# A change to a kernel

A Trainium2 kernel in Tile. Each change is traced through the code before it is run; then its result is given, and at the end why.

## The inputs

From the reference program:

~~~python
D_MODEL = 1024
BATCH = 1
SEQ = 256
DEPTH = 1
GRID_W = 64
N_MEM = 256
EPS = 1e-6
ATT_HEADS = 8
ATT_KV_HEADS = 2
ATT_HEAD_DIM = 64
ATT_WIDTH = ATT_HEADS * ATT_HEAD_DIM
KV_WIDTH = ATT_KV_HEADS * ATT_HEAD_DIM
ROPE_THETA = 10000.0
Q_BLOCK = 128
SGU_GROUPS = 4
SGU_WIDTH = 512
SGU_GROUP_CH = SGU_WIDTH // SGU_GROUPS
SGU_CHUNK = 128
IN_COLS = ATT_WIDTH + 2 * KV_WIDTH + 2 * SGU_WIDTH + 2 * D_MODEL
X_HEADS = 4
X_HEAD_DIM = 128
X_WIDTH = X_HEADS * X_HEAD_DIM
N_GROUPS = 4
EXPERTS_PER_GROUP = 4
N_EXPERTS = N_GROUPS * EXPERTS_PER_GROUP
TOP_K = 2
D_EXPERT = 512
DEPTH_2 = 2
N_MIXERS = 2
SB_HEADS = 16
SB_HEAD_DIM = D_MODEL // SB_HEADS
RET_HEADS = 8
RET_QK_DIM = D_MODEL // RET_HEADS
RET_V_DIM = 2 * RET_QK_DIM
RET_CHUNK = 128
ROPE_BASE = 10000.0
N_EXPERTS_2 = 16
EXPERTS_PER_GROUP_2 = N_EXPERTS_2 // N_GROUPS
D_EXPERT_2 = D_MODEL // 2
N_SB = (DEPTH_2 + 1) // 2
N_RET = DEPTH_2 // 2
DEEPNORM_ALPHA = (2 * DEPTH_2) ** 0.25
LN_EPS = 1e-5
def setup_inputs(seed=0):
    out = dict(first_inputs(seed))
    for name, value in second_inputs(seed + 1).items():
        if name != "x":
            out[name + "_2"] = value
    return out
def setup_inputs(seed=0):
    import zlib
    import numpy as np
    out = dict(_drawn_inputs(seed))
    spreads = {}
    factors = {'b_rg': 2.683, 'ret_gn_g_2': 8.0, 'router_b_2': 8.0}
    for name, (base, spread) in spreads.items():
        noise = np.random.default_rng([zlib.crc32(name.encode()), seed]).standard_normal(out[name].shape)
        drawn = base * np.exp(spread * noise) if base else spread * noise
        out[name] = __import__('jax').numpy.asarray(drawn.astype(out[name].dtype))
    for name, factor in factors.items():
        out[name] = (out[name] * factor).astype(out[name].dtype)
    return out
~~~

## The kernel

This version passes the check below. Parts that the changes do not touch are left out, as marked.

~~~python
from contextlib import ExitStack
import numpy as np
import concourse.bass as bass
from concourse import mybir
F32 = mybir.dt.float32
F32R = mybir.dt.float32r
I32 = mybir.dt.int32
AF = mybir.ActivationFunctionType
ALU = mybir.AluOpType
AX = mybir.AxisListType.X
PSUM = bass.MemoryType.PSUM
P = 128
D = 1024
EPS = 1e-6
# ... lines 15 to 44 stand in the diff
        t = self.k.b8(f"w{i}")
        self.k.nc.sync.dma_start(t[:], self.units[i][0])
        self.tiles.append(t)
    def fill(self, n, end=None):
        while len(self.tiles) - self.done < n and len(self.tiles) < (end or len(self.units)):
            self.load()
    def pop(self, ada):
        i = self.of[ada].pop(0)
        while len(self.tiles) <= i:
# ... lines 54 to 60 stand in the diff
        t = self.tiles[i]
        self.tiles[i] = None
        return t[:].rearrange("p (a b) -> p a b", a=4)
    def _split(self, i, h):
        k = self.k
        w = self.tiles[i][:, h * 1024 : (h + 1) * 1024]
        if h:
            self.tiles[i] = None
        hl = k.b8(f"hl{i}", F32R)
        wh, wl = hl[:, 0:1024], hl[:, 1024:2048]
        k.nc.scalar.copy(wh, w)
        k.nc.vector.tensor_sub(wl, w, wh.bitcast(F32))
        self.ready[i, h] = hl
    def split_ahead(self, n, h0=0):
        for j, i in enumerate(self.of[False][: n + 1]):
            if i >= len(self.tiles) or self.units[i][1] == "m":
                return
            for h in range(2):
                if n > 0:
                    if (i, h) not in self.ready:
                        self._split(i, h)
                    n -= 1
    def halves(self):
        i = self.pop(False)
        assert self.units[i][1] == "d", (i, self.units[i])
        for h in range(2):
            if (i, h) not in self.ready:
# ... lines 88 to 90 left out
            else:
                if (i, 1) not in self.ready:
                    self._split(i, 1)
                self.split_ahead(DEPTH - 1)
            yield self.ready.pop((i, h))
class Kernel:
    def __init__(self, ctx, tc, ap, dbg=None, stop=None):
        self.tc, self.nc, self.ap, self.dbg, self.stop = tc, tc.nc, ap, dbg, stop
# ... lines 99 to 105 stand in the diff
        self.auxp = mk("aux", 4, space=PSUM)
        self.n = 0
    def nm(self, s):
        self.n += 1
        return f"{s}_{self.n}"
    def b8(self, name, dt=F32, shape=(P, 2048)):
        return self.p8.tile(list(shape), dt, tag="b8", name=self.nm(name))
    def b4(self, name, dt=F32, shape=(P, 1024)):
        return self.p4.tile(list(shape), dt, tag="b4", name=self.nm(name))
    def b2(self, name, dt=F32, shape=(P, 512)):
        return self.p2.tile(list(shape), dt, tag="b2", name=self.nm(name))
    def sm(self, name, shape, dt=F32, tag=None, bufs=None):
        w = int(np.prod(shape[1:]))
        w = 1 << (w - 1).bit_length()
        if tag is None:
            tag, bufs = f"s{w}", bufs or (12 if w <= 32 else 3)
        return self.ps_.tile(list(shape), dt, tag=tag, name=self.nm(name), bufs=bufs or 2)
    def keep(self, name, shape, dt=F32):
        return self.pc.tile(list(shape), dt, tag=name, name=name)
    def mm(self, name="mm"):
        return self.mmp.tile([P, 512], F32, tag="mm", name=self.nm(name))
    def aux(self, name="ax"):
        return self.auxp.tile([P, 512], F32, tag="ax", name=self.nm(name))
    def dump(self, name, ap):
        if self.dbg is not None and name in self.dbg:
            self.nc.gpsimd.dma_start(self.dbg[name], ap)
    def cst(self, a, n=1):
        return self.C[:, a : a + n]
    def vec(self, a, n=1):
        return self.V[:, a : a + n]
    def tables(self, name):
        self.tc.keep_in_program_order(self.nc.scalar.preload_act_table_set(name))
# ... lines 138 to 150 left out
    def stats(self, x, name, st=None):
# ... lines 152 to 165 left out
    def rms(self, x, name, st=None):
        nc = self.nc
        mv = self.stats(x, name, st)
        ms = self.sm(name + "q", [P, 2])
# ... lines 170 to 172 left out
    def normed(self, x, name, st=None, out=None):
        nc = self.nc
        r = self.rms(x, name, st)
        xn = self.b8(name + "n") if out is None else out
        for t in range(2):
            nc.vector.tensor_scalar(xn[:, t * D : (t + 1) * D], x[:, t * D : (t + 1) * D], r[:, t : t + 1], None, ALU.mult)
        return xn
# ... lines 180 to 182 left out
    def trans(self, src, name, nk, scale=None, shift=None, parts=True, full=False):
        nc = self.nc
        H = L = Y = None
        if parts:
            H = self.b8(name + "H", F32R, (P, nk, 256)) if nk > 4 else self.b4(name + "H", F32R, (P, nk, 256))
            L = self.b8(name + "L", F32R, (P, nk, 256)) if nk > 4 else self.b4(name + "L", F32R, (P, nk, 256))
        if full:
            Y = self.b8(name + "Y", F32, (P, nk, 256))
# ... lines 191 to 217 left out
        for _ in gen:
# ... lines 219 to 222 left out
    def dense(self, H, L, nu, evac, k0=0, nk4=4, ncol=512, ps=None, begin=True, end=True):
# ... lines 224 to 227 left out
        for u in range(nu):
            for h, hl in enumerate(self.S.halves()):
# ... lines 230 to 232 left out
                first, last = begin and u == 0 and h == 0, end and u == nu - 1 and h == 1
# ... lines 234 to 244 left out
    def denseT(self, H, L, nu, evac):
        nc = self.nc
        ps = [self.mm("dt") for _ in range(4)]
        for u in range(nu):
            for h, hl in enumerate(self.S.halves()):
                wh = hl[:, :1024].rearrange("p (a b) -> p a b", a=2)
                wl = hl[:, 1024:].rearrange("p (a b) -> p a b", a=2)
                del hl
                first, last = u == 0 and h == 0, u == nu - 1 and h == 1
                for j in range(4):
                    o = ps[j][:, :256]
                    cs = slice(j * P, (j + 1) * P)
                    for c in range(2):
                        k = u * 4 + h * 2 + c
                        nc.tensor.matmul(o, wh[:, c, cs], H[:, k, :], start=(first and c == 0), stop=False)
                        nc.tensor.matmul(o, wh[:, c, cs], L[:, k, :], start=False, stop=False)
                        nc.tensor.matmul(o, wl[:, c, cs], H[:, k, :], start=False, stop=(last and c == 1))
                    if last:
                        evac(j, o)
                yield
    def setup(self):
        nc = self.nc
        self.C = self.keep("cst", [P, NCST])
        self.V = self.keep("vec", [P, NVEC])
        self.rows = self.keep("rows", [32, 512])
        self.x = self.b8("x")
        nc.sync.dma_start(self.x[:, :D], self.ap["x"][:P])
        nc.scalar.dma_start(self.x[:, D:], self.ap["x"][P:])
        nc.scalar.dma_start(self.V[:], self.ap["vec"])
# ... lines 274 to 279 stand in the diff
        m = self.sm(name + "m", [P, 2])
        nc.vector.tensor_reduce(m[:], s3, AX, ALU.max)
        nc.vector.tensor_scalar(m[:], m[:], -scale, None, ALU.mult)
        e = self.b2(name + "e")
        s = self.sm(name + "s", [P, 2])
        for i in range(2):
            nc.scalar.activation(e[:, i * 256 : (i + 1) * 256], ps[:, i * 256 : (i + 1) * 256], AF.Exp, bias=m[:, i : i + 1], scale=scale, accum_out=s[:, i : i + 1])
        r = self.sm(name + "r", [P, 2])
        nc.vector.reciprocal(r[:], s[:])
        for i in range(2):
            nc.vector.tensor_scalar(e[:, i * 256 : (i + 1) * 256], e[:, i * 256 : (i + 1) * 256], r[:, i : i + 1], None, ALU.mult)
        return e
    def probT(self, e, name):
        nc = self.nc
        ps = self.aux(name)
        for kt in range(2):
            for qt in range(2):
                nc.tensor.transpose(ps[:, (kt * 2 + qt) * P : (kt * 2 + qt + 1) * P], e[:, qt * 256 + kt * P : qt * 256 + (kt + 1) * P], self.ident)
        pt = self.b2(name + "T")
        nc.vector.tensor_copy(pt[:], ps[:])
        return pt
    def block1(self):
# ... lines 302 to 306 left out
        hH, hL, _ = self.T(lambda t, k: xn[:, t * D + k * P : t * D + (k + 1) * P], "h", 8, scale=lambda k: self.vec(V_GMIX + k))
# ... lines 308 to 342 left out
        for i, (h0, nh) in enumerate(((0, 8), (8, 2))):
            src = qk[:, :, h0 * 64 : (h0 + nh) * 64].rearrange("p t (h d) -> p t h d", d=64)
            dst = qr[:, :, h0 * 64 : (h0 + nh) * 64].rearrange("p t (h d) -> p t h d", d=64)
            for t in range(2):
                xe, xo = src[:, t, :, 0:32], src[:, t, :, 32:64]
# ... lines 348 to 359 left out
            def f(t, ps):
                nc.scalar.activation(uv[:, i, t, :], ps[:], AF.Gelu_apprx_tanh)
# ... lines 362 to 382 left out
            def f(t, ps):
                nc.scalar.activation(sig[i][:, t * D + n * 512 : t * D + (n + 1) * 512], ps[:], AF.Tanh, scale=0.5)
# ... lines 385 to 389 left out
        fill = gates()
# ... lines 391 to 422 left out
        sH, sL, _ = self.T(lambda t, k: yg[:, t * 512 + k * P : t * 512 + (k + 1) * P], "sg", 4)
        del vm, yg, uv
        def ev_y(i, n):
            def f(t, ps):
                o = sig[i][:, t * D + n * 512 : t * D + (n + 1) * 512]
                nc.vector.scalar_tensor_tensor(o, o, 1.0, ps[:], ALU.add, ALU.mult)
                if i == 1:
                    a = sig[0][:, t * D + n * 512 : t * D + (n + 1) * 512]
                    nc.gpsimd.tensor_add(a, a, o)
# ... lines 432 to 435 left out
        gH, gL, _ = self.T(lambda t, k: mn[:, t * D + k * P : t * D + (k + 1) * P], "g", 8, scale=lambda k: self.vec(V_GMEM + k))
# ... lines 437 to 439 left out
        mH, mL, _ = self.T(lambda t, k: m[:, t * D + k * P : t * D + (k + 1) * P], "m", 8, scale=0.5)
# ... lines 441 to 443 left out
            def f(t, ps):
                o = x[:, t * D + n * 512 : t * D + (n + 1) * 512]
                nc.vector.tensor_add(o, o, ps[:])
                self.part_stats(x, st, t, n)
            return f
        st = self.new_stats("xc")
# ... lines 450 to 461 left out
        cH, cL, _ = self.T(lambda t, k: xn[:, t * D + k * P : t * D + (k + 1) * P], "c", 8, scale=lambda k: self.vec(V_GCROSS + k))
# ... lines 463 to 476 left out
        fill = self.dense(gH, gL, 2, ev_cv)
# ... lines 478 to 484 left out
        for h in range(4):
            pt = pts.pop(0)
# ... lines 487 to 492 left out
        st = self.new_stats("xm")
# ... lines 494 to 501 left out
        st = self.sm("sgs", [P, 2, 6])
# ... lines 503 to 536 left out
        self.ada, self.ada_open = {}, []
# ... lines 538 to 553 left out
    def ada_post(self):
        nc = self.nc
        while self.ada_open:
            a, n, ps = self.ada_open.pop(0)
            tT = self.ada[a]
            part = self.b2("part")
            nc.scalar.copy(part[:], ps[:])
            del ps
            if n < 4:
                pt = self.aux("adt")
                for j in range(4):
                    nc.tensor.matmul(pt[:, j : j + 1], part[:, j * P : (j + 1) * P], self.cst(C_SELA), start=True, stop=True)
                b = self.vec(V_ADAB + a * 16 + n * 4, 4)
                o = tT[:, n * 4 : n * 4 + 4]
                if n < 2:
                    nc.vector.tensor_add(o, pt[:, :4], b)
                else:
                    nc.vector.scalar_tensor_tensor(o, pt[:, :4], 1.0, b, ALU.add, ALU.add)
                if n == 3:
                    if a:
                        q = self.sm("cmb", [P, 8])
                        nc.vector.tensor_mul(q[:], self.vec(V_LNB + 8 * (a - 1), 8), tT[:, 8:16])
                        nc.vector.tensor_add(tT[:, 0:8], tT[:, 0:8], q[:])
                    nc.vector.tensor_mul(tT[:, 8:16], tT[:, 8:16], self.vec(V_LNG + 8 * (a - 1) if a else V_GF, 8))
            else:
                pg = self.aux("adg")
                nc.tensor.matmul(pg[:32, :], self.sel(R_ADAG + 2 * a + n - 4), part[:], start=True, stop=True)
                nc.vector.tensor_add(self.rows[:], self.rows[:], pg[:32, :])
    def sel(self, r):
        return self.C[:, C_SELW + 31 - r : C_SELW + 63 - r]
    def row_tile(self, r, add=0.0):
# ... lines 585 to 596 left out
        for _ in range(n):
# ... lines 598 to 606 left out
    def first_max(self, L, n, key, name):
# ... lines 608 to 610 left out
        oh = self.sm(name + "o", [P, 2, n])
# ... lines 612 to 617 left out
    def route(self, lg, first):
# ... lines 619 to 624 left out
        else:
            el = lg[:, :, 0:16]
            m = self.sm("lm", [P, 2])
            nc.vector.tensor_reduce(m[:], el, AX, ALU.max)
# ... lines 629 to 632 left out
            nc.vector.tensor_reduce(s[:], pr[:], AX, ALU.add)
# ... lines 634 to 641 left out
            nc.vector.tensor_reduce(gs[:].rearrange("p t g -> p (t g)"), sums[:], AX, ALU.max)
            goh, _ = self.first_max(gs[:], 4, key4, "g")
        off = self.sm("of", [P, 2, 4])
        nc.vector.tensor_scalar(off[:], goh[:], BIG, -BIG, ALU.mult, ALU.add)
        ml = self.sm("ml", [P, 2, 16])
        for t in range(2):
            e3 = el[:, t].rearrange("p (g e) -> p g e", e=4)
            m3 = ml[:, t].rearrange("p (g e) -> p g e", e=4)
            nc.vector.tensor_mul(m3, e3, goh[:, t].unsqueeze(2).to_broadcast([P, 4, 4]))
            nc.vector.tensor_add(m3, m3, off[:, t].unsqueeze(2).to_broadcast([P, 4, 4]))
# ... lines 652 to 658 stand in the diff
        nc.vector.tensor_sub(w2[:], m2[:], m1[:])
        nc.scalar.activation(w2[:], w2[:], AF.Exp)
        w1 = self.sm("w1", [P, 2])
        nc.vector.tensor_scalar(w1[:], w2[:], 1.0, None, ALU.add)
        nc.vector.reciprocal(w1[:], w1[:])
        if first:
# ... lines 665 to 668 left out
            nc.vector.tensor_reduce(gv[:], ge[:], AX, ALU.add)
            nc.vector.reciprocal(gv[:], gv[:])
            nc.vector.tensor_mul(w1[:], w1[:], gv[:])
        nc.vector.tensor_mul(w2[:], w2[:], w1[:])
        cb = self.sm("cb", [P, 2, 16])
        tp = self.sm("ct", [P, 2, 16])
        nc.vector.tensor_mul(cb[:], o1[:], bc(w1, 16))
# ... lines 676 to 793 stand in the diff
                    pc = B["pc"]
                    nc.tensor.matmul(pc[:], PT[:, t * P : (t + 1) * P], yh[:], start=True, stop=False)
                    nc.tensor.matmul(pc[:], PT[:, t * P : (t + 1) * P], yl[:], start=False, stop=True)
                    a = x[:, t * D + n * 512 : t * D + (n + 1) * 512]
# ... lines 798 to 875 stand in the diff
        va = self.sm(name + "v", [P, 2])
        nc.vector.tensor_scalar(va[:], mv[:, :, 1], LN_EPS, None, ALU.add)
        rs = self.rsqrt(va[:], 2, name)
        for t in range(2):
            o = x[:, t * D : (t + 1) * D]
            nc.vector.tensor_scalar(o, o, mv[:, t, 0:1], rs[:, t : t + 1], ALU.subtract, ALU.mult)
    def last_norm(self, x, st, g, b):
# ... lines 883 to 885 left out
        nc.vector.tensor_scalar(va[:], mv[:, :, 1], LN_EPS, None, ALU.add)
        rs = self.rsqrt(va[:], 2, "nl")
        off = self.sm("nlo", [P, 1])
        nc.vector.scalar_tensor_tensor(off[:], mv[:, 1, 0:1], -1.0, rs[:, 1:2], ALU.mult, ALU.mult)
        for t, n in ((1, 1), (0, 0), (0, 1), (1, 0)):
            c = slice(n * 512, (n + 1) * 512)
            o = x[:, t * D + n * 512 : t * D + (n + 1) * 512]
            if (t, n) == (1, 1):
                nc.scalar.activation(o, o, AF.Identity, bias=off[:], scale=rs[:, 1:2])
                nc.gpsimd.tensor_mul(o, o, g[:, c])
                nc.gpsimd.tensor_add(o, o, b[:, c])
            else:
                nc.vector.scalar_tensor_tensor(o, o, mv[:, t, 0:1], g[:, c], ALU.subtract, ALU.mult)
                nc.vector.scalar_tensor_tensor(o, o, rs[:, t : t + 1], b[:, c], ALU.mult, ALU.add)
# ... lines 900 to 914 left out
    def stick(self, x, rows, gate):
        nc = self.nc
        tT = self.ada[0]
        hH, hL, _ = self.T(lambda t, k: x[:, t * D + k * P : t * D + (k + 1) * P], "b", 8, scale=lambda k: tT[:, 8 + k : 9 + k], shift=lambda k: tT[:, k : k + 1])
        self.ada_post()
        self.S.look = 7
# ... lines 921 to 924 left out
                def f(j, ps):
                    nc.scalar.activation(dst[:, i * 4 + j, :], ps, AF.Copy, scale=sc)
# ... lines 927 to 932 left out
        tri, ntri = self.cst(C_TRI, P), self.cst(C_NTRI, P)
# ... lines 934 to 989 left out
        fill = proj(1)
# ... lines 991 to 995 left out
        rows = None
        st = self.new_stats("n0")
        ps = [[self.mm("dn") for _ in range(2)] for _ in range(2)]
        def ev_r(n):
            def f(t, ps):
                self.residual(x, ps[:], gate, t, n)
                self.part_stats(x, st, t, n)
# ... lines 1003 to 1006 left out
        fill = half(0)
# ... lines 1008 to 1019 left out
        after = [self.row_tile(R_LNG), self.row_tile(R_LNB)]
        self.S.look = 11
# ... lines 1022 to 1057 left out
    def retain(self, x, rows):
        nc = self.nc
        tT = self.ada[2]
        hH, hL, _ = self.T(lambda t, k: x[:, t * D + k * P : t * D + (k + 1) * P], "e", 8, scale=lambda k: tT[:, 8 + k : 9 + k], shift=lambda k: tT[:, k : k + 1])
        self.ada_post()
        self.S.look = 5
# ... lines 1064 to 1070 left out
            def f(j, ps):
                held[j] = ps
                if j % 2:
                    a, b = held.pop(j - 1), ps
                    t1, t2 = self.b2("t1", F32, (P, 256)), self.b2("t2", F32, (P, 256))
                    oa, ob = dst[:, i * 4 + j - 1, :], dst[:, i * 4 + j, :]
                    nc.vector.tensor_mul(oa, a, cos[:])
                    nc.vector.tensor_mul(t1[:], b, sin[:])
                    nc.vector.tensor_mul(ob, b, cos[:])
                    nc.vector.tensor_mul(t2[:], a, sin[:])
                    nc.gpsimd.tensor_sub(oa, oa, t1[:])
                    nc.gpsimd.tensor_add(ob, ob, t2[:])
# ... lines 1083 to 1093 left out
        def sc(c, h0):
# ... lines 1095 to 1102 left out
            for i in range(2):
                pt = self.b2("rp", F32, (P, 384))
# ... lines 1105 to 1132 left out
        fill = proj(1)
# ... lines 1134 to 1161 left out
        fill = gates()
# ... lines 1163 to 1170 left out
        gate, g2, b2 = self.gate_row(2), self.row_tile(R_LNG + 4), self.row_tile(R_LNB + 4)
        TH, TL = [], []
        for b in range(2):
            H, L, _ = self.T(lambda t, k: o[t][:, b * D + k * P : b * D + (k + 1) * P], "q", 8, scale=lambda k: self.vec(V_GN + b * 8 + k))
# ... lines 1175 to 1184 left out
        st = self.new_stats("n2")
        def ev_r(n):
            def f(t, ps):
                self.residual(x, ps[:], gate, t, n)
                self.part_stats(x, st, t, n)
            return f
        for n in range(2):
            self.S.look = 8 + 3 * n
            self.do(self.dense(Cat(TH), Cat(TL), 4, ev_r(n)))
        return st, [g2, b2]
    def run(self):
# ... lines 1196 to 1200 left out
        self.S = Stream(self, plan, 6)
        self.S.fill(5)
        self.ada_init()
        st = self.block1()
        x = self.x
        held = {}
# ... lines 1207 to 1213 stand in the diff
        self.normed(x, "xf", st, out=x)
        st, (g, b) = self.stick(x, held.pop("r"), held.pop("g"))
        for i in range(2):
            self.lnexp()
            self.norm2(x, st, f"n{2 * i}")
            def done():
                nonlocal g, b
                self.affine(x, g, b, f"x_mix{i}")
                g = b = None
                if i == 0:
                    self.tabs = self.angles()
                return self.gate_row(2 * i + 1)
# ... lines 1226 to 1232 stand in the diff
                self.norm2(x, st, "n1")
                st, (g, b) = self.retain(x, held.pop("r"))
        self.last_norm(x, st, *held.pop("r"))
def _dense_units(W):
    K, N = W.shape
    return W.reshape(K // 512, 4, P, N // 512, 512).transpose(3, 0, 2, 1, 4).reshape(-1, P, 2048)
def _expert_units(G, U, Dn):
    def gu(W):
        return W.reshape(8, 2, 2, 4, P, 512).transpose(0, 2, 1, 4, 3, 5).reshape(8, 4, P, 2048)
    d = Dn.reshape(8, 2, 4, P, 2, 512).transpose(0, 4, 1, 3, 2, 5).reshape(8, 4, P, 2048)
    return np.concatenate([gu(G), gu(U), d], axis=1).reshape(96, P, 2048)
def _col(v):
    return v.reshape(-1, P).T
def constants():
    c = np.zeros((P, NCST), np.float32)
    i = np.arange(P)
# ... lines 1249 to 1257 stand in the diff
    c[:, C_INVF] = np.tile(inv.astype(np.float32), 2)
    rows = 256 // 64
    rid = np.repeat(np.arange(rows), 64).astype(np.float32)
    cid = np.tile(np.arange(64), rows).astype(np.float32)
    fr = (10000.0 ** (-np.arange(16, dtype=np.float32) / 16)).astype(np.float32)
    ang = np.concatenate([rid[:, None] * fr, cid[:, None] * fr], axis=-1).astype(np.float32)
# ... lines 1264 to 1266 left out
    c[:, C_KEY16 : C_KEY16 + 16] = 16 - np.arange(16)
    c[:, C_KEY4 : C_KEY4 + 4] = 4 - np.arange(4)
    c[:, C_ONE] = 1.0
    c[:, C_NONE] = -1.0
    lg = np.log(1.0 - np.exp2(-5.0 - np.arange(8)))
    d = np.arange(256)[None, :] - i[:, None]
    dec = np.where(d[:, None, :] >= 0, np.exp(np.maximum(d, 0)[:, None, :] * lg[None, :, None]), 0.0) * P ** -0.5
    return c, np.ascontiguousarray(dec.astype(np.float32).reshape(P, 2048))
def layout(a):
    f = lambda n: np.asarray(a[n])
    cst, decay = constants()
    perm = np.concatenate([np.arange(0, 64, 2), np.arange(1, 64, 2)])
    W = f("w_in")[0]
# ... lines 1280 to 1292 left out
    ada = np.concatenate([_dense_units(f("ada_w_2")[i, j]) for i in range(2) for j in range(2)])
    sb = f("sb_w_in_2")[0]
    s2 = np.concatenate([_dense_units(sb[:, o + 512 * i : o + 512 * i + 512]) for i in range(2) for o in (0, D, 2 * D)] + [_dense_units(f("sb_w_out_2")[0])[[0, 2, 1, 3]]])
    rw = f("ret_w_in_2")[0]
    rp = np.concatenate([np.concatenate([h * P + 64 * ab + np.arange(64) for h in (2 * c, 2 * c + 1)]) for c in range(4) for ab in range(2)])
    rq, rk, rv, rg = rw[:, :D][:, rp], rw[:, D : 2 * D][:, rp], rw[:, 2 * D : 4 * D], rw[:, 4 * D :]
    s3 = np.concatenate([_dense_units(m) for i in range(2) for m in (rq[:, 512 * i : 512 * i + 512], rk[:, 512 * i : 512 * i + 512], rv[:, D * i : D * i + D])] + [_dense_units(rg), _dense_units(f("ret_w_out_2")[0])])
    ins = {
        "x": f("x")[0], "mem": f("mem")[0], "cst": cst, "decay": decay,
        "pos": np.broadcast_to(f("positions_2")[0][None, :], (P, 256)),
        "w1": d1, "wa": ada, "w2": s2, "w3": s3,
        "e1": _expert_units(f("w_gate")[0], f("w_up")[0], f("w_down")[0]),
# ... lines 1305 to 1307 left out
    vec = np.zeros((P, NVEC), np.float32)
    for o, n in ((V_GMIX, "g_mix"), (V_GCROSS, "g_cross"), (V_GMEM, "g_mem"), (V_GMOE, "g_moe"), (V_C, "c_2")):
        vec[:, o : o + 8] = _col(f(n)[0])
    vec[:, V_GN : V_GN + 16] = _col(f("ret_gn_g_2")[0])
    vec[:, V_BS : V_BS + 4] = f("b_s")[0].T
    ab = f("ada_b_2").reshape(4, 3 * D)
# ... lines 1314 to 1321 stand in the diff
    ins["wst"] = f("w_s")[0].transpose(2, 0, 1).reshape(P, 512)
    ins["vec"] = vec
    rows = np.zeros((32, 512), np.float32)
    rows[R_GFINAL : R_GFINAL + 2] = f("g_final").reshape(2, 512)
    rows[R_LNG : R_LNG + 8] = f("ln_g_2").reshape(8, 512)
    rows[R_LNB : R_LNB + 8] = f("ln_b_2").reshape(8, 512)
# ... lines 1328 to 1334 stand in the diff
def order():
    plan, pos = [], {}
    def take(name, n, kind="d"):
        p = pos.get(name, 0)
        plan.extend((name, i, kind) for i in range(p, p + n))
        pos[name] = p + n
    ada = lambda n: take("wa", n, "a")
    ada(2)
    take("w1", 19)
    ada(4)
    take("w1", 10)
    ada(2)
    take("w1", 2)
    ada(8)
    take("e1", 96, "m")
    ada(4)
    take("w2", 12)
    for i in range(2):
        take("w2", 1)
        ada(4)
    take("w2", 2)
    ada(8)
# ... lines 1357 to 1383 left out
~~~

## The check

Each version is built for the chip and then run in the instruction-level simulator with its race detector on. The run must end, and the outputs must be finite and agree with the reference within bounds. A version can fail by a data race, a semaphore race, a deadlock, NaN or inf, wrong values, a read of memory that it has not written, or a refusal by the build. The simulator fills memory that was never written with NaN and refuses most reads of bytes that still belong to an earlier tile. Tile gives a tile its slot at its first write; tiles of one tag take their slots in the order in which the code first writes them, while other ready work may be reordered; a deadlock over slots is found when the kernel is built.

## Change 1, to the kernel above

~~~diff
--- before.py
+++ after.py
@@ -15,30 +15,33 @@
 LN_EPS = 1e-5
 ALPHA = float((2 * 2) ** 0.25)
 BIG = 1e30
+XP, NX = 5, 4
 DEPTH = 2
 RING = 15
 C_ID, C_TRI, C_NTRI, C_IOTA = 0, 128, 256, 384
-C_SLOT = 640
 C_SELA = 644
 C_INVF = 645
 C_COS, C_SIN = 646, 710
 C_KEY16, C_KEY4 = 774, 790
 C_ONE, C_NONE = 794, 795
 C_SELW = 796
-NCST = 859
+C_SELJ = 859
+C_UNIT = 891
+NCST = 907
 V_GMIX, V_GCROSS, V_GMEM, V_GMOE = 0, 8, 16, 24
 V_C, V_GN, V_BS = 32, 40, 56
 V_ADAB = 60
-V_WR1, V_WR2 = 124, 284
-V_GF = 412
-V_LNG, V_LNB = 420, 452
-NVEC = 484
+V_WR1, V_WR2 = 124, 380
+V_B1, V_B2 = 636, 637
+V_GF = 638
+V_LNG, V_LNB = 646, 678
+NVEC = 710
 R_GFINAL, R_LNG, R_LNB, R_ADAG, R_SGU, R_MISC = 0, 2, 10, 18, 26, 28
-M_B1, M_B2, M_GQ, M_GK = 0, 20, 36, 100
+M_GQ, M_GK = 0, 64
 class Stream:
     def __init__(self, k, units, look):
         self.k, self.units, self.look = k, units, look
-        self.tiles, self.ready, self.done = [], {}, 0
+        self.tiles, self.ready, self.done, self.end = [], {}, 0, None
         self.of = {w: [i for i, u in enumerate(units) if (u[1] == "a") == w] for w in (False, True)}
     def load(self):
         i = len(self.tiles)
@@ -54,7 +57,7 @@
             self.load()
         self.done += 1
         if self.look:
-            self.fill(self.look)
+            self.fill(self.look, self.end)
         return i
     def raw(self, ada=False):
         i = self.pop(ada)
@@ -99,7 +102,7 @@
         mk = lambda name, bufs, **kw: ctx.enter_context(tc.tile_pool(name=name, bufs=bufs, **kw))
         self.p8 = mk("p8", 18)
         self.p4 = mk("p4", 4)
-        self.p2 = mk("p2", 10)
+        self.p2 = mk("p2", 12)
         self.ps_ = mk("ps", 3)
         self.pc = mk("pc", 1)
         self.mmp = mk("mm", 4, space=PSUM)
@@ -274,6 +277,9 @@
         nc.scalar.dma_start(self.C[:], self.ap["cst"])
         nc.scalar.dma_start(self.rows[:], self.ap["rows"])
         self.ident = self.cst(C_ID, P)
+        self.tri = self.keep("tri", [P, 2 * P], F32R)
+        nc.gpsimd.tensor_copy(self.tri[:, :P], self.cst(C_TRI, P))
+        nc.gpsimd.tensor_copy(self.tri[:, P:], self.cst(C_ONE).to_broadcast([P, P]))
     def softmax(self, ps, scale, name):
         nc = self.nc
         s3 = ps[:].rearrange("p (a b) -> p a b", a=2)
@@ -652,7 +658,7 @@
         o1, m1 = self.first_max(ml[:], 16, key16, "e")
         nc.vector.scalar_tensor_tensor(ml[:], o1[:], -2 * BIG, ml[:], ALU.mult, ALU.add)
         o2, m2 = self.first_max(ml[:], 16, key16, "f")
-        sel = self.sm("sl", [P, 2, 16])
+        sel = self.sm("sl", [P, 2, 16], F32R)
         nc.vector.tensor_add(sel[:], o1[:], o2[:])
         yield sel
         w2 = self.sm("w2", [P, 2])
@@ -676,118 +682,96 @@
         nc.vector.tensor_mul(tp[:], o2[:], bc(w2, 16))
         nc.vector.tensor_add(cb[:], cb[:], tp[:])
         yield cb
-    def moe(self, xs, sc_v, sh_v, first, x, split_done=None, hook=None, st=None, tail=0, nada=(0, 0)):
-        nc, tc = self.nc, self.tc
-        S = self.S
+    def moe(self, xs, sc_v, sh_v, first, x, units, split_done=None, hook=None, st=None, tail=0, nada=(0, 0)):
+        nc, tc, S = self.nc, self.tc, self.S
         gate = None
         S.look = 0
-        S.fill(12 if first else 13)
+        S.fill(RING - 3 if first else RING - 2)
         col = lambda a: (lambda k: a[:, k : k + 1])
         self.ada_step(nada[0])
         _, _, Y = self.T(lambda t, k: xs[:, t * D + k * P : t * D + (k + 1) * P], "r", 8, scale=col(sc_v), shift=None if sh_v is None else col(sh_v), parts=False, full=True)
         self.ada_post()
         xh, xl = self.split_nat(xs, "xs")
         del xs
-        nr, v0, m0 = (20, V_WR1, M_B1) if first else (16, V_WR2, M_B2)
-        pl = self.aux("lg")
+        v0, b0 = (V_WR1, V_B1) if first else (V_WR2, V_B2)
+        ps, pl = self.aux("lp"), self.aux("lg")
+        for r in range(2):
+            for j in range(4):
+                k = 4 * r + j
+                nc.tensor.matmul(ps[32 * j : 32 * j + 32, :256], self.vec(v0 + 32 * k, 32), Y[:, k, :], start=(r == 0), stop=(r == 1), tile_position=(0, 32 * j))
+        del Y
+        part = self.b2("lpart", F32, (P, 256))
+        nc.vector.tensor_scalar(part[:], ps[:, :256], self.vec(b0), None, ALU.add)
         for t in range(2):
-            o = pl[:, t * 32 : t * 32 + nr]
-            for k in range(8):
-                nc.tensor.matmul(o, Y[:, k, t * P : (t + 1) * P], self.vec(v0 + k * nr, nr), start=(k == 0), stop=False)
-            nc.tensor.matmul(o, self.C[:32, C_ID + R_MISC : C_ID + R_MISC + 1].to_broadcast([32, P]), self.rows[:, m0 : m0 + nr], start=False, stop=True)
-        del Y
+            nc.tensor.matmul(pl[:, t * 32 : (t + 1) * 32], part[:, t * P : (t + 1) * P], self.cst(C_SELJ, 32), start=True, stop=True)
         S.fill(RING)
         self.ada_step(nada[1])
         lg = self.sm("lg", [P, 2, 32])
-        nc.vector.tensor_copy(lg[:, :, :nr], pl[:, :64].rearrange("p (t n) -> p t n", t=2)[:, :, :nr])
+        nc.vector.tensor_copy(lg[:], pl[:, :64].rearrange("p (t n) -> p t n", t=2))
         r = self.route(lg, first)
         sel = next(r)
         pp = self.aux("pos")
-        nc.tensor.matmul(pp[:, 0:16], self.cst(C_TRI, P), sel[:, 0, :], start=True, stop=True)
-        nc.tensor.matmul(pp[:, 16:32], self.cst(C_TRI, P), sel[:, 1, :], start=True, stop=False)
-        nc.tensor.matmul(pp[:, 16:32], self.cst(C_ONE).to_broadcast([P, P]), sel[:, 0, :], start=False, stop=True)
-        nc.tensor.matmul(pp[:, 32:48], self.cst(C_ONE).to_broadcast([P, P]), sel[:, 0, :], start=True, stop=False)
-        nc.tensor.matmul(pp[:, 32:48], self.cst(C_ONE).to_broadcast([P, P]), sel[:, 1, :], start=False, stop=True)
+        tri, ones = self.tri[:, :P], self.tri[:, P:]
+        for o, ms in ((0, ((tri, 0),)), (16, ((tri, 1), (ones, 0))), (32, ((ones, 0), (ones, 1)))):
+            for i, (m, t) in enumerate(ms):
+                nc.tensor.matmul(pp[:, o : o + 16], m, sel[:, t, :], start=(i == 0), stop=(i == len(ms) - 1))
         pm = self.sm("pm", [P, 2, 16], tag="pm")
-        nc.vector.scalar_tensor_tensor(pm[:], pp[:, 0:32].rearrange("p (t e) -> p t e", t=2), 1.0, sel[:], ALU.add, ALU.mult)
+        nc.vector.scalar_tensor_tensor(pm[:], pp[:, 0:32].rearrange("p (t e) -> p t e", t=2), 1.0, sel[:].bitcast(F32), ALU.add, ALU.mult)
         nc.vector.tensor_scalar(pm[:], pm[:], -1.0, None, ALU.add)
-        cn = self.sm("cn", [P, 8])
-        nc.vector.tensor_reduce(cn[:], pp[:, 32:48].rearrange("p (a b) -> p a b", b=2), AX, ALU.max)
-        ci = self.sm("ci", [P, 8], I32, tag="ci")
-        nc.vector.tensor_copy(ci[:], cn[:])
-        pt = self.aux("pT")
-        for t in range(2):
-            nc.tensor.transpose(pt[:16, t * P : (t + 1) * P], pm[:, t, :], self.ident)
-        pmT = self.sm("pmT", [16, 256], tag="pmT")
-        nc.vector.tensor_copy(pmT[:], pt[:16, :256])
-        cb = self.sm("cbk", [P, 2, 16], tag="cbk")
-        nc.vector.tensor_copy(cb[:], next(r)[:])
-        self.tables("silu_and_others")
-        self.ada_post()
-        def prep(p, j, B, wsl):
-            e0, n = 2 * p, len(B["xt"])
-            O, ne = B["O"], 2 * len(B["xt"])
-            nc.vector.tensor_tensor(
-                O[:], pm[:, :, e0 : e0 + ne].unsqueeze(3).to_broadcast([P, 2, ne, 64]),
-                self.cst(C_IOTA + 64 * j, 64).unsqueeze(1).unsqueeze(1).to_broadcast([P, 2, ne, 64]), ALU.is_equal)
-            o2 = O[:].rearrange("p t e s -> p t (e s)")
-            m, w = 4 // n, 128 * n
+        def dispatch(O, xts, px):
+            n = len(xts)
+            m, w = 4 // n, P * n
             for k0 in range(0, 8, m):
-                ps = self.aux("px") if B["px"] is None else B["px"][k0 // m % 2]
+                ps = px(k0 // m)
                 for c in range(m):
                     k = k0 + c
                     q = ps[:, c * w : (c + 1) * w]
                     for t in range(2):
                         ww = slice(t * D + k * P, t * D + (k + 1) * P)
-                        nc.tensor.matmul(q, xh[:, ww], o2[:, t, :], start=(t == 0), stop=False)
-                        nc.tensor.matmul(q, xl[:, ww], o2[:, t, :], start=False, stop=(t == 1))
-                for i, xt in enumerate(B["xt"]):
+                        nc.tensor.matmul(q, xh[:, ww], O[:, t, :], start=(t == 0), stop=False)
+                        nc.tensor.matmul(q, xl[:, ww], O[:, t, :], start=False, stop=(t == 1))
+                for i, xt in enumerate(xts):
                     xo = xt[:, k0 : k0 + m, :]
                     ip = ps[:].rearrange("p (c s) -> p c s", c=m)[:, :, i * P : (i + 1) * P]
                     nc.vector.tensor_mul(xo, ip, sc_v[:, k0 : k0 + m].unsqueeze(2).to_broadcast([P, m, P]))
                     if sh_v is not None:
                         nc.gpsimd.tensor_add(xo, xo, sh_v[:, k0 : k0 + m].unsqueeze(2).to_broadcast([P, m, P]))
-            pw = B["ph"]
-            for i in range(n):
-                q = pw[:, i * 16 : (i + 1) * 16]
-                for t in range(2):
-                    nc.tensor.matmul(q, o2[:, t, i * P : (i + 1) * P].bitcast(F32), cb[:, t, :], start=(t == 0), stop=(t == 1))
-            for i in range(n):
-                c = i * 16 + e0 + 2 * i
-                nc.vector.tensor_copy(wsl[:64, i : i + 1], pw[:64, c : c + 1])
-                nc.vector.tensor_copy(wsl[64:, i : i + 1], pw[64:, c + 1 : c + 2])
-        def times(xt, mat, ps):
+        def prod(out, lhs, ws, c, start, stop):
+            if len(ws) == 1:
+                nc.tensor.matmul(out, lhs, ws[0][:, c, :], start=start, stop=stop)
+                return
+            for e in range(2):
+                nc.tensor.matmul(out[64 * e : 64 * e + 64, :], lhs[:, 64 * e : 64 * e + 64], ws[e][:, c, :], start=start, stop=stop, tile_position=(0, 64 * e))
+        def times(xt, get, ps):
             for kh in range(2):
-                ws = mat(kh)
+                ws = get()
                 for c in range(4):
                     k = kh * 4 + c
-                    for e in range(2):
-                        nc.tensor.matmul(ps[64 * e : 64 * e + 64, :], xt[:, k, 64 * e : 64 * e + 64], ws[e][:, c, :], start=(k == 0), stop=(k == 7), tile_position=(0, 64 * e))
-        def hidden(hid, pu, hT, B):
-            nc.vector.tensor_mul(hid, hid, pu[:])
-            ps = B["ph"]
+                    prod(ps[:], xt[:, k, :], ws, c, k == 0, k == 7)
+                del ws
+        def hidden(hid, pu, hT, ps):
+            nc.vector.tensor_mul(hid[:], hid[:], pu[:])
             for c in range(4):
                 nc.tensor.transpose(ps[:, c * P : (c + 1) * P], hid[:, c * P : (c + 1) * P], self.ident)
-            nc.scalar.copy(hT, ps[:])
-        def down(p, j, hT, wsl, d, B, last=False):
-            e0 = 2 * p
-            pP, PT = B["pP"], B["PT"]
-            for e in range(2):
-                nc.tensor.matmul(pP[64 * e : 64 * e + 64, :256], self.C[:16, C_ID + e0 + e : C_ID + e0 + e + 1].to_broadcast([16, 64]), pmT[:], start=True, stop=True, tile_position=(0, 64 * e))
-            nc.vector.tensor_scalar(PT[:], pP[:, :256], self.cst(C_SLOT + j), None, ALU.is_equal)
+            nc.scalar.copy(hT[:], ps[:])
+        def back(O, o0, PT, ps):
+            for t in range(2):
+                nc.tensor.transpose(ps[:, t * P : (t + 1) * P], O[:, t, o0 : o0 + P].bitcast(F32), self.ident)
+            nc.scalar.copy(PT[:], ps[:, :256])
+        def down(hT, get, w, PT, B, last=False):
             for n in range(2):
-                ws = d(n)
+                ws = get()
                 py = B["py"][n]
                 for c in range(4):
-                    for e in range(2):
-                        nc.tensor.matmul(py[64 * e : 64 * e + 64, :], hT[:, c * P + 64 * e : c * P + 64 * e + 64], ws[e][:, c, :], start=(c == 0), stop=(c == 3), tile_position=(0, 64 * e))
+                    prod(py[:], hT[:, c * P : (c + 1) * P], ws, c, c == 0, c == 3)
+                del ws
                 yh, yl = B["yh"][n], B["yl"][n]
                 if gate is None:
-                    nc.scalar.activation(yh[:], py[:], AF.Copy, scale=wsl)
-                    nc.vector.scalar_tensor_tensor(yl[:], py[:], wsl, yh[:].bitcast(F32), ALU.mult, ALU.subtract)
+                    nc.scalar.activation(yh[:], py[:], AF.Copy, scale=w)
+                    nc.vector.scalar_tensor_tensor(yl[:], py[:], w, yh[:].bitcast(F32), ALU.mult, ALU.subtract)
                 else:
                     y = B["y"]
-                    nc.vector.scalar_tensor_tensor(y[:], py[:], wsl, gate[:, n * 512 : (n + 1) * 512], ALU.mult, ALU.mult)
+                    nc.vector.scalar_tensor_tensor(y[:], py[:], w, gate[:, n * 512 : (n + 1) * 512], ALU.mult, ALU.mult)
                     nc.scalar.copy(yh[:], y[:])
                     nc.vector.tensor_sub(yl[:], y[:], yh[:].bitcast(F32))
                 for t in range(2):
@@ -798,78 +782,125 @@
                     nc.vector.tensor_add(a, a, pc[:])
                     if last:
                         self.part_stats(x, st, t, n)
-        def units():
-            got = {}
-            def f(i):
-                if i not in got:
-                    got[i] = (S.raw(), S.raw())
-                return got[i]
-            return f
-        end = S.of[False][95] + 1 + tail
-        S.fill(RING, end)
-        xts = wsl = None
+        def tiles():
+            return {
+                "py": [self.mm("py") for _ in range(2)], "pc": self.mm("pc"), "y": None if gate is None else self.b2("y"),
+                "yh": [self.b2("yh", F32R) for _ in range(2)], "yl": [self.b2("yl", F32R) for _ in range(2)],
+            }
+        def pair_prep(p, cb):
+            O = self.b2("O", F32R, (P, 2, 256))
+            nc.vector.tensor_tensor(
+                O[:].rearrange("p t (e s) -> p t e s", e=4), pm[:, :, 2 * p : 2 * p + 4].unsqueeze(3).to_broadcast([P, 2, 4, 64]),
+                self.cst(C_IOTA, 64).unsqueeze(1).unsqueeze(1).to_broadcast([P, 2, 4, 64]), ALU.is_equal)
+            xts = [self.b4("XT", F32, (P, 8, P)) for _ in range(2)]
+            dispatch(O, xts, lambda k: self.aux("px"))
+            return O, xts
+        def slot_weights(p, O, cb):
+            wsl, pw = self.sm("ws", [P, 2], tag="ws"), self.aux("pw")
+            for i in range(2):
+                for t in range(2):
+                    nc.tensor.matmul(pw[:, i * 16 : (i + 1) * 16], O[:, t, i * P : (i + 1) * P].bitcast(F32), cb[:, t, :], start=(t == 0), stop=(t == 1))
+            for i in range(2):
+                c = i * 16 + 2 * (p + i)
+                nc.vector.tensor_copy(wsl[:64, i : i + 1], pw[:64, c : c + 1])
+                nc.vector.tensor_copy(wsl[64:, i : i + 1], pw[64:, c + 1 : c + 2])
+            return wsl
+        O, xts = pair_prep(0, None)
+        cb = self.sm("cbk", [P, 2, 16], tag="cbk")
+        nc.vector.tensor_copy(cb[:], next(r)[:])
+        self.tables("silu_and_others")
+        self.ada_post()
+        need, base = self.sm("need", [P, 16], tag="need"), self.sm("base", [P, 16], tag="base")
+        t0, tot, ci = self.sm("nd", [P, 16]), self.sm("nt", [P, 1]), self.sm("ci", [P, 1], I32, tag="ci")
+        nc.vector.tensor_scalar(need[:], pp[:, 32:48], 64.5, None, ALU.is_gt)
+        nc.vector.tensor_scalar(t0[:], pp[:, 32:48], 192.5, None, ALU.is_gt)
+        nc.vector.tensor_add(need[:], need[:], t0[:])
+        nc.vector.tensor_reduce(tot[:], need[:], AX, ALU.add)
+        nc.vector.tensor_copy(ci[:], tot[:])
+        nc.vector.tensor_scalar(base[:], need[:], 0.0, 64.0, ALU.mult, ALU.add)
+        def extra(X):
+            key, oh, m = X["k"], X["oh"], X["m"]
+            nc.vector.tensor_scalar(key[:], need[:], 0.5, None, ALU.is_gt)
+            nc.vector.tensor_mul(key[:], key[:], self.cst(C_KEY16, 16))
+            nc.vector.tensor_reduce(m[:, 0:1], key[:], AX, ALU.max)
+            nc.vector.tensor_scalar(oh[:], key[:], m[:, 0:1], None, ALU.is_equal)
+            nc.vector.tensor_mul(key[:], oh[:], self.cst(C_UNIT, 16))
+            nc.vector.tensor_reduce(m[:, 1:2], key[:], AX, ALU.add)
+            nc.vector.tensor_copy(X["ui"][:], m[:, 1:2])
+            nc.vector.tensor_mul(key[:], oh[:], base[:])
+            nc.vector.tensor_reduce(m[:, 2:3], key[:], AX, ALU.add)
+            o2 = oh[:].unsqueeze(1).to_broadcast([P, 2, 16])
+            nc.vector.tensor_mul(X["q"][:], pm[:], o2)
+            nc.vector.tensor_reduce(m[:, 4:6], X["q"][:], AX, ALU.add)
+            nc.vector.tensor_scalar(m[:, 4:6], m[:, 4:6], m[:, 2:3], None, ALU.subtract)
+            nc.vector.tensor_mul(X["q"][:], cb[:], o2)
+            nc.vector.tensor_reduce(m[:, 6:8], X["q"][:], AX, ALU.add)
+            nc.vector.tensor_sub(need[:], need[:], oh[:])
+            nc.vector.scalar_tensor_tensor(base[:], oh[:], 128.0, base[:], ALU.mult, ALU.add)
+            u = nc.values_load(X["ui"][0:1, 0:1], engines=[mybir.EngineType.SP], min_val=0, max_val=85)
+            W = X["W"]
+            loads = iter(range(6))
+            def get():
+                i = next(loads)
+                w = W[i % len(W)]
+                nc.sync.dma_start(w[:], units[2 * i :][bass.ds(u, 1)].rearrange("a p c -> p (a c)"))
+                return (w[:].rearrange("p (a b) -> p a b", a=4),)
+            O, xt = X["O"], X["xt"]
+            nc.vector.tensor_tensor(O[:], m[:, 4:6].unsqueeze(2).to_broadcast([P, 2, P]), self.cst(C_IOTA, P).unsqueeze(1).to_broadcast([P, 2, P]), ALU.is_equal)
+            dispatch(O, [xt], lambda k: X["px"][k])
+            pw = X["px"][0]
+            for t in range(2):
+                nc.tensor.matmul(pw[:, 0:1], O[:, t, :].bitcast(F32), m[:, 6 + t : 7 + t], start=(t == 0), stop=(t == 1))
+            nc.vector.tensor_copy(m[:, 3:4], pw[:, 0:1])
+            times(xt, get, X["pg"])
+            nc.scalar.activation(X["hid"][:], X["pg"][:], AF.Silu)
+            times(xt, get, X["pg"])
+            hidden(X["hid"], X["pg"], X["hT"], X["px"][1])
+            back(O, 0, X["PT"], X["px"][0])
+            down(X["hT"], get, m[:, 3:4], X["PT"], X)
+        def extras():
+            X = dict(
+                tiles(), k=self.sm("xk", [P, 16]), oh=self.sm("xo", [P, 16]), m=self.sm("xm", [P, 8]), ui=self.sm("xu", [P, 1], I32),
+                q=self.sm("xq", [P, 2, 16]), O=self.b2("Ox", F32R, (P, 2, P)), xt=self.b4("XTx", F32, (P, 8, P)),
+                px=[self.aux("px") for _ in range(2)], pg=self.mm("pg"), hid=self.b2("hid"), hT=self.b2("hT"),
+                PT=self.b2("PT", F32R, (P, 256)), W=[self.b8("wx") for _ in range(NX)])
+            more = nc.values_load(ci[0:1, 0:1], min_val=0, max_val=7)
+            with ExitStack() as inner:
+                for n in range(7):
+                    inner.enter_context(tc.If(more > n))
+                    extra(X)
+        two = lambda: (S.raw(), S.raw())
+        S.end = S.of[False][95] + 1 + tail
+        S.look = RING
+        S.fill(RING, S.end)
+        wsl = None
         for p in range(8):
-            g, u, d = units(), units(), units()
-            pg = self.mm("pg")
             if p % 2 == 0:
-                xts, wsl = [self.b4("XT", F32, (P, 8, P)) for _ in range(2)], self.sm("ws", [P, 2], tag="ws")
-                prep(p, 0, {"O": self.b2("O", F32R, (P, 2, 4, 64)), "xt": xts, "px": None, "ph": self.aux("ph")}, wsl)
-            xt, ws = xts[p % 2], wsl[:, p % 2 : p % 2 + 1]
-            hid, hT = self.b2("hid"), self.b2("hT")
-            times(xt, g, pg)
+                if p:
+                    O, xts = pair_prep(p, cb)
+                wsl = slot_weights(p, O, cb)
+            pg, pu, hid, hT, PT = self.mm("pg"), self.mm("pu"), self.b2("hid"), self.b2("hT"), self.b2("PT", F32R, (P, 256))
+            times(xts[p % 2], two, pg)
             nc.scalar.activation(hid[:], pg[:], AF.Silu)
             if p == 0 and split_done is not None:
                 gate = split_done()
-            X = {
-                "O": self.b2("Ox", F32R, (P, 2, 2, 64)), "xt": [self.b4("XTx", F32, (P, 8, P))],
-                "px": [self.aux("px") for _ in range(2)], "ph": self.aux("ph"),
-            }
-            hx, wx = self.sm("hx", [P, 3, 512], tag="hx", bufs=1), self.sm("wx", [P, 3], tag="wx")
-            more = nc.values_load(ci[0:1, p : p + 1], min_val=0, max_val=256)
-            def extra_gate(j):
-                prep(p, j, X, wx[:, j - 1 : j])
-                times(X["xt"][0], g, pg)
-                nc.scalar.activation(hx[:, j - 1, :], pg[:], AF.Silu)
-            with tc.If(more > 64):
-                with tc.If(more > 128):
-                    extra_gate(2)
-                    extra_gate(3)
-                extra_gate(1)
-            del g
-            S.fill(RING, end)
-            pu = self.mm("pu")
-            X["ph"] = self.aux("ph")
-            times(xt, u, pu)
-            hidden(hid[:], pu, hT[:], X)
-            X.update({
-                "PT": self.b2("PT", F32R, (P, 256)), "pP": self.aux("pP"), "y": None if gate is None else self.b2("y"),
-                "py": [self.mm("py") for _ in range(2)], "pc": self.mm("pc"),
-                "yh": [self.b2("yh", F32R) for _ in range(2)], "yl": [self.b2("yl", F32R) for _ in range(2)],
-            })
-            d(0), d(1)
-            def extra(j):
-                if j > 1:
-                    prep(p, j, X, wx[:, j - 1 : j])
-                times(X["xt"][0], u, pu)
-                hidden(hx[:, j - 1, :], pu, hx[:, j - 1, :], X)
-                down(p, j, hx[:, j - 1, :], wx[:, j - 1 : j], d, X)
-            with tc.If(more > 64):
-                extra(1)
-                with tc.If(more > 128):
-                    extra(2)
-                    extra(3)
-            del u
-            B = {k: X[k] for k in ("PT", "pP", "y", "py", "pc", "yh", "yl")}
-            X = None
-            S.fill(RING - 4, end)
+            if p == XP - 1:
+                S.look = RING - NX
+            times(xts[p % 2], two, pu)
+            back(O, p % 2 * P, PT, self.aux("pP"))
+            hidden(hid, pu, hT, self.aux("ph"))
+            del pg, pu, hid
             if p == 7:
                 del xh, xl
                 if hook is not None:
                     hook()
-            down(p, 0, hT[:], ws, d, B, p == 7)
-            del B, d, pg, pu, hid, hT, xt
-            if p < 7:
-                S.fill(RING, end)
+            down(hT, two, wsl[:, p % 2 : p % 2 + 1], PT, tiles(), p == 7)
+            del hT, PT
+            if p == XP - 1:
+                extras()
+                S.look = RING
+                S.fill(RING, S.end)
+        S.end, S.look = None, 0
     def norm2(self, x, st, name):
         nc = self.nc
         mv = self.stats(x, name, st)
@@ -1207,7 +1238,7 @@
         def rows1():
             held["r"], held["g"] = [self.row_tile(R_GFINAL)], self.gate_row(0)
         sx, st = st, self.new_stats("xf")
-        self.moe(self.normed(x, "xm", sx), self.vec(V_GMOE, 8), None, True, x, hook=rows1, st=st, tail=6, nada=(4, 4))
+        self.moe(self.normed(x, "xm", sx), self.vec(V_GMOE, 8), None, True, x, ap["e1"], hook=rows1, st=st, tail=6, nada=(4, 4))
         self.dump("x_moe1", x[:])
         self.lnexp()
         self.ada_step(4)
@@ -1226,7 +1257,7 @@
             def rows2():
                 held["r"] = [self.row_tile(R_LNG + 4 * i + 2), self.row_tile(R_LNB + 4 * i + 2)]
             st = self.new_stats("xe")
-            self.moe(x, self.ada[2 * i + 1][:, 8:16], self.ada[2 * i + 1][:, 0:8], False, x, split_done=done, hook=rows2, st=st, tail=0 if i else 8, nada=(4, 0 if i else 4))
+            self.moe(x, self.ada[2 * i + 1][:, 8:16], self.ada[2 * i + 1][:, 0:8], False, x, ap[f"e{2 + i}"], split_done=done, hook=rows2, st=st, tail=0 if i else 8, nada=(4, 0 if i else 4))
             self.lnexp()
             if i == 0:
                 self.ada_step(4)
@@ -1249,9 +1280,9 @@
     c[:, C_ID : C_ID + P] = np.eye(P)
     c[:, C_TRI : C_TRI + P] = i[:, None] < i[None, :]
     c[:, C_NTRI : C_NTRI + P] = -(i[:, None] >= i[None, :]).astype(np.float32)
-    c[:, C_IOTA : C_IOTA + 256] = np.arange(256)
-    for j in range(4):
-        c[:, C_SLOT + j] = i % 64 + 64 * j
+    c[:, C_IOTA : C_IOTA + 128] = np.arange(128)
+    c[:, C_SELJ : C_SELJ + 32] = i[:, None] % 32 == np.arange(32)
+    c[:, C_UNIT : C_UNIT + 16] = np.arange(16) // 2 * 12 + np.arange(16) % 2
     c[0::32, C_SELA] = 1.0
     c[0::32, C_SELW + 31] = 1.0
     inv = 1.0 / (10000.0 ** (np.arange(0, P, 2, dtype=np.float32) / np.float32(P)))
@@ -1314,8 +1345,10 @@
     for i in range(4):
         vec[:, V_ADAB + 16 * i : V_ADAB + 16 * i + 16] = _col(ab[i, : 2 * D])
     r1 = np.concatenate([f("w_rg")[0], f("w_re")[0]], axis=1)
-    vec[:, V_WR1 : V_WR1 + 160] = r1.reshape(8, P, 20).transpose(1, 0, 2).reshape(P, 160)
-    vec[:, V_WR2 : V_WR2 + 128] = f("router_w_2").reshape(8, P, 16).transpose(1, 0, 2).reshape(P, 128)
+    for o, w, b, bs in ((V_WR1, r1, V_B1, ("b_rg", "b_re")), (V_WR2, f("router_w_2"), V_B2, ("router_b_2",))):
+        n = w.shape[1]
+        vec[:, o : o + 256].reshape(P, 8, 32)[:, :, :n] = w.reshape(8, P, n).transpose(1, 0, 2)
+        vec[:n, b] = np.concatenate([f(q).reshape(-1) for q in bs])
     vec[:, V_GF : V_GF + 8] = _col(f("g_final"))
     for o, n in ((V_LNG, "ln_g_2"), (V_LNB, "ln_b_2")):
         vec[:, o : o + 32] = _col(f(n).reshape(4 * D))
@@ -1328,7 +1361,6 @@
     rows[R_ADAG : R_ADAG + 8] = ab[:, 2 * D :].reshape(8, 512)
     rows[R_SGU], rows[R_SGU + 1] = f("sgu_ln_g")[0], f("sgu_ln_b")[0]
     m = rows[R_MISC]
-    m[0:4], m[4:20], m[20:36] = f("b_rg")[0], f("b_re")[0], f("router_b_2")
     m[M_GQ : M_GQ + 64], m[M_GK : M_GK + 64] = f("g_q")[0][perm], f("g_k")[0][perm]
     ins["rows"] = rows
     return {k: np.ascontiguousarray(v) for k, v in ins.items()}
~~~

### Trace

1. Hunks in diff order.
   - Constants: `C_SLOT` goes; `C_SELJ`, `C_UNIT`, `V_B1`, `V_B2` come; `V_WR*` widen to 256 columns.
   - `Stream`: `end` limits the refill in `pop`.
   - Pools: `p2` goes from 10 to 12.
   - `setup`: new F32R tile `tri`.
   - `route`: `sel` becomes F32R.
   - `moe`: router on four column tiles, `pair_prep`, `slot_weights`, `back`, and the overflow path `extras` with seven nested Ifs and runtime-indexed weight loads into four `wx` tiles of tag b8.
   - `run`: passes `ap["e1"]` and `ap[f"e{2 + i}"]`.
   - `constants`/`layout`: fill the new columns.

2. Column maps. V: 124+256=380, +256=636, biases at 636 and 637, `V_GF` 638..645, `V_LNG` 646..677, `V_LNB` 678..709, `NVEC` 710. C: `C_SELW` 796..858, `C_SELJ` 859..890, `C_UNIT` 891..906, `NCST` 907. Nothing overlaps. Does `vec[:, o : o + 256].reshape(P, 8, 32)[:, :, :n] = ...` write a copy? Splitting the last axis of a strided slice is a view, so the bytes reach `vec`. Unset columns are host zeros.

3. Router. For r=0, j=0..3 uses k=0..3; for r=1, k=4..7. Output j occupies partitions 32j..32j+31, one quadrant. Could the `start` of j=1 wipe j=0's partial sum? The Trainium skill (PSUM) states that a first matmul clears the bank only over the quadrants it writes, so the four groups are independent. Each stationary operand is [128,32], and positions (0,0),(0,32),(0,64),(0,96) match the output partitions. `part` adds the bias on rows 0..19 or 0..15 only; `C_SELJ` sums partitions with equal index mod 32, so each bias counts once. All 32 columns of `lg` are written.

4. Positions. `sel` holds 0/1; `tri` is copied by GpSimd from SBUF constants, which touches no PSUM. Both matmul operands are now F32R, and sums up to 256 are exact. The three groups in `pp` run one after another, so a later `start` meets only finished sums. The vector read uses `sel[:].bitcast(F32)`.

5. Base slots. At p=0, `O` covers experts 0..3, 64 slots each; XT[0] takes columns 0..127, XT[1] 128..255. At p=6 it covers experts 12..15. In `slot_weights`, `c = i * 16 + 2 * (p + i)` gives 0 and 18 at p=0, hence experts 0/1 and 2/3, as needed. `cb` is written before that call. `back` transposes tokens×128 slots twice into 256 columns; `PT` is slots×tokens, the shape the scatter matmul wants. O's values are exact.

6. Overflow arithmetic. `need` is 1 above 64 and 2 above 192. Count 65: base 64, extra slots 64..191. Count 192 still fits; 193 gets a second extra from base 192. Can the total exceed the declared 7? There are 512 selections: seven at 65 use 455, eight need 520; two extras cost 193, dearer than 130. Seven is the maximum. Unselected tokens give -1-base, never an iota value. Columns 0,1,2,4..7 of `m` are written before use, and 3 before `down`.

7. Runtime index. An expert pair stores gate (kh,e), up, down (n,e), twelve units. Expert e's i-th load sits at 12·(e//2)+2i+e%2. The code reads `units[2 * i :][bass.ds(u, 1)]` with u=`C_UNIT`; expert 15, i=5: 10+85=95, the last row. The call order is gate kh 0,1, up 0,1, down 0,1. `W[i % 4]` rewrites W[0] at i=4, after gate's matmuls; Tile tracks that write-after-read.

8. b8 slots. x, xh, xl plus 15 stream tiles fill 18. At p=4, look 15 holds through gate; up then pops four without refill, leaving 11, and down keeps 11. At `extras`: 3+11+4=18. `pop` refills before the popped tile's readers are traced, so can a load wait for ever? It waits only for matmuls whose own tiles were loaded earlier on the queue, so no cycle forms. `S.of[False][95]` is taken before any expert pop, so the end is right.

9. b4 slots. At the second moe's p=0: g, b, XT, XT make four; the gate row follows `g = b = None`, provided `row_tile`, which is left out, uses that tag. Extras: two XT, gate, XTx, four again. At p=2 `pair_prep` writes new XT while the names `O, xts` still hold the old ones. Does this strand slots? A release depends on a tile's accessors, and the old tiles' last readers are the p=1 matmuls and dispatch writes, all traced earlier. The wait can be met.

10. b2: extras need O, Ox, hid, hT, PT, y, two yh, two yl, ten of twelve. Space: `p2` adds 4096 B, `tri` 1024, V 904, C 192, the new small tags `need` and `base` 256; `hx` alone returned 6144 and two `pmT` 2048. Growth closes.

11. PSUM. Extras hold py, py, pc, pg (four mm) and two px. `pp` stays live across `pair_prep(0)`; px takes the remaining aux slots in turn and `need` depends on no px, so both proceed. `px(k0//m)` yields 0 and 1 for n=1, inside the list.

12. Nested Ifs. Every extras tile is first written at n=0, which encloses all later levels, so no inner level reads an unwritten tile. `ui` is written by VectorE before the SP load inside the same block. x receives the extras before p=7, where `part_stats` is taken.

13. Weighing. No certain fault was found. The riskiest new access is the register-indexed load with four recycled `wx` tiles, closed by `u` ≤ 85 against 86 rows and by `S.look = RING - NX`. Left-out lines (`ap` in `run`, the e2/e3 keys, `row_tile`) stay unverified. The forecast is a pass.

Verdict before the run: it passes the check (chance of passing: 75 in 100).

### Result

The version passed the check.

## Why change 1 passed

A near version deadlocked:

~~~text
DeadlockException: Deadlock detected!
Tile hl147_723_4460 (needed by I-4461, InstTensorCopy from kernel.py::74) is waiting for a slot of tag 'b8' of pool 'p8' (bufs=18); all of that tag's slots are held by bH_695_4377, bL_696_4378, w147_659_4211, w148_660_4221, w149_677_4318, w150_678_4320, w151_679_4322, w152_680_4324, w153_681_4326, w154_682_4328, w155_683_4330, w156_684_4332, w157_685_4334, w158_686_4336, w159_687_4342, w160_689_4349, w161_690_4355, x_1_79.
If the tiles on a line above must be live at the same time, raise bufs= for their tag or give some of them another tag.
  line 1412, in kernel: with tile.TileContext(nc) as tc:
~~~

From that version to this one:

~~~diff
--- before.py
+++ after.py
@@ -901,5 +901,5 @@
                 S.look = RING
                 S.fill(RING, S.end)
-        S.end = None
+        S.end, S.look = None, 0
     def norm2(self, x, st, name):
         nc = self.nc
~~~

The riskiest place is the exit from `moe`. The change makes `pop` refill with `self.fill(self.look, self.end)` and raises `S.look` to `RING` (15) during the expert loop. The line `S.end, S.look = None, 0` turns refilling off again.

The near version wrote only `S.end = None`. After the first `moe`, `self.ada_step(4)` then pops with look 15 and no limit. Counting `order()`, 47 units precede `e1`, so `e1` is 47 to 142, the ada units are 143 to 146, and `w2` starts at 147. With `tail=6` the end is 149, so `w147` and `w148` are already loaded. Four ada pops make `done` 147 and load up to `w161`: 15 waiting tiles.

`stick` makes `bH` and `bL`; with `x` that is 18, the message's list. `_split` of `w147` needs `hl147`, yet `w147` is freed only after its splits. `stick` sets `S.look = 7` before that split but only after these loads, and a lower look frees nothing already loaded. The slot count comes from code and message; with look 0 these ada pops load nothing. Tile finds the cycle at build, so no program reaches a chip.

The trace in hindsight. The forecast was right. Step 8 came nearest: its counts 3+15 and 3+11+4 recount to 18, but it stopped inside `moe` and did not follow `S.look` past the last line, where the near version breaks. Step 13 named the indexed load instead; its bound recounts, 85+10=95. Step 9 rested on the left-out `row_tile`, and step 13 on left-out keys of `ap`; the pass settles both for the build and simulator only.

To carry over. When a prefetcher gains persistent depth and limit fields, check the values left at the function's exit: count the tiles that later pops load before the next reset, together with the tiles the next consumer must allocate from that tag.
